# A change to a kernel

A Trainium2 kernel in Tile. Each change is traced through the code before it is run; then its result is given, and at the end why.

## The inputs

From the reference program:

~~~python
D_MODEL = 1024
BATCH = 1
SEQ = 1024
DEPTH = 1
SSD_EXPAND = 2
D_INNER = SSD_EXPAND * D_MODEL
SSD_HEAD_DIM = 64
SSD_HEADS = D_INNER // SSD_HEAD_DIM
SSD_GROUPS = 4
SSD_HEADS_PER_GROUP = SSD_HEADS // SSD_GROUPS
SSD_STATE = 128
SSD_CONV = 4
SSD_CHUNK = 128
SSD_CONV_DIM = D_INNER + 2 * SSD_GROUPS * SSD_STATE
MLA_HEADS = 16
MLA_Q_LORA = 256
MLA_KV_LORA = 128
MLA_NOPE = 64
MLA_ROPE = 32
MLA_QK_DIM = MLA_NOPE + MLA_ROPE
MLA_V_DIM = 64
MLA_WIDTH = MLA_HEADS * MLA_V_DIM
ROPE_THETA = 10000.0
ATTN_Q_BLOCK = 128
D_FF = 2816
FFN_CONV = 3
NORM_EPS = 1e-6
OFF_Z = D_INNER
OFF_XBC = OFF_Z + SSD_CONV_DIM
OFF_DT = OFF_XBC + SSD_HEADS
OFF_QA = OFF_DT + MLA_Q_LORA
OFF_KVA = OFF_QA + MLA_KV_LORA
OFF_KR = OFF_KVA + MLA_ROPE
IN_COLS = OFF_KR + 2 * D_MODEL
kernel_name = "hybrid_ssd_mla_gated_convffn"
~~~

The reference program's inputs, by name, type and shape:

~~~text
x: float32 [1, 1024, 1024]
norm_mix_g: float32 [1, 1024]
w_in: float32 [1, 1024, 7616]
conv_ssd_w: float32 [1, 4, 3072]
conv_ssd_b: float32 [1, 3072]
dt_bias: float32 [1, 32]
a_log: float32 [1, 32]
d_skip: float32 [1, 32]
ssd_norm_g: float32 [1, 2048]
w_ssd_proj: float32 [1, 2048, 1024]
q_a_norm_g: float32 [1, 256]
w_uq: float32 [1, 256, 1536]
kv_a_norm_g: float32 [1, 128]
w_ukv: float32 [1, 128, 2048]
q_norm_g: float32 [1, 96]
k_norm_g: float32 [1, 96]
w_mla_proj: float32 [1, 1024, 1024]
gate_b: float32 [1, 2048]
w_o: float32 [1, 1024, 1024]
norm_ffn_g: float32 [1, 1024]
w_up: float32 [1, 1024, 5632]
conv_ffn_w: float32 [1, 3, 5632]
conv_ffn_b: float32 [1, 5632]
w_down: float32 [1, 2816, 1024]
~~~

## The kernel

This version passes the check below. Parts that the changes do not touch are left out, as marked.

~~~python
from contextlib import ExitStack
import numpy as np
import concourse.bass as bass
import concourse.tile as tile
from concourse import mybir
from concourse._compat import with_exitstack
F32 = mybir.dt.float32
F32R = mybir.dt.float32r
I32 = mybir.dt.int32
AF = mybir.ActivationFunctionType
ALU = mybir.AluOpType
AX = mybir.AxisListType
PSUM = bass.MemoryType.PSUM
P = 128
T = 1024
NT = T // P
D = 1024
KD = D // P
EPS = 1e-6
NEG = -1.0e30
HEADS = 32
GROUPS = 4
MH = 16
FFT = 22
QSCALE = 96.0 ** -0.5
CG_MIX = 0
CG_CONVW = CG_MIX + 8
CG_CONVB = CG_CONVW + 24 * 4
CG_GATEB = CG_CONVB + 24
CG_SSDG = CG_GATEB + 16
CG_DSKIP = CG_SSDG + 16
CG_QA = CG_DSKIP + 16
CG_KVA = CG_QA + 2
CG_QG = CG_KVA + 1
CG_KG = CG_QG + 1
CG_FFNG = CG_KG + 1
CG_FW = CG_FFNG + 8
CG_FB = CG_FW + 44 * 3
CG_DTB = CG_FB + 44
CG_ALOG = CG_DTB + 32
CG_QR = CG_ALOG + 32
CG_KR = CG_QR + 32
NCOL = CG_KR + 32
CC_ID = 0
CC_TRI = CC_ID + 128
CC_ONE = CC_TRI + 128
NCON = CC_ONE + 128
PACE = (
# ... lines 49 to 58 left out
WARM = 16
@with_exitstack
def tile_hybrid_layer(ctx: ExitStack, tc: tile.TileContext, x, cols, cons, w_main, w_small, w_uq, w_ukv,
                      w_ssd, w_mla, w_o, w_up, w_down, out, pace=PACE):
    nc = tc.nc
    V, S, G, PE = nc.vector, nc.scalar, nc.gpsimd, nc.tensor
    const = ctx.enter_context(tc.tile_pool(name="const", bufs=1))
    dram = ctx.enter_context(tc.tile_pool(name="dram", bufs=1, space=bass.MemoryType.DRAM))
    wpool = ctx.enter_context(tc.tile_pool(name="wpool", bufs=2))
    lt = ctx.enter_context(tc.tile_pool(name="lt", bufs=3))
    hp = ctx.enter_context(tc.tile_pool(name="hp", bufs=16))
    pl = ctx.enter_context(tc.tile_pool(name="pl", bufs=2, space=PSUM))
    ac_d = dram.tile([HEADS, T], F32, name="ac_d")
    at_d = dram.tile([D, T], F32, name="at_d")
    l_d = dram.tile([MH, T], F32, name="l_d")
    y_d = dram.tile([2 * D, T], F32, name="y_d")
    z_d = dram.tile([2 * D, T], F32, name="z_d")
    g_d = dram.tile([2 * D, T], F32, name="g_d")
    m_d = dram.tile([D, T], F32, name="m_d")
    x2_d = dram.tile([T, D], F32, name="x2_d")
    cl = const.tile([P, NCOL], F32, name="cl")
    cn = const.tile([P, NCON], F32, name="cn")
# ... lines 81 to 83 left out
    hgb = const.tile([P, 16], F32, name="hgb")
    hds = const.tile([P, 16], F32, name="hds")
    qg = const.tile([P, 1], F32, name="qg")
    dtt = const.tile([P, NT, HEADS], F32, name="dtt")
    dte = const.tile([P, NT, HEADS], F32, name="dte")
    acum = const.tile([P, NT, HEADS], F32, name="acum")
    cdec = const.tile([P, NT, HEADS], F32, name="cdec")
    def col(c):
        return cl[:, c:c + 1]
    def hs_(half):
        return slice(half * 512, half * 512 + 512)
    def rsqrt_mean(dst, ss, n):
        w = dst.shape[1]
        v = const.tile([P, 32], F32, name="rsv", bufs=1)[:, 0:w]
        a = const.tile([P, 32], F32, name="rsa", bufs=1)[:, 0:w]
        V.tensor_scalar(v, ss, 1.0 / n, EPS, op0=ALU.mult, op1=ALU.add)
        V.tensor_scalar(dst.bitcast(I32), v.bitcast(I32), 1, None, op0=ALU.logical_shift_right)
        V.tensor_scalar(dst.bitcast(I32), dst.bitcast(I32), -1.0, float(0x5F3759DF), op0=ALU.mult, op1=ALU.add)
        for _ in range(3):
            V.scalar_tensor_tensor(a, dst, -0.5, v, op0=ALU.mult, op1=ALU.mult)
            V.tensor_tensor(a, a, dst, op=ALU.mult)
            V.scalar_tensor_tensor(dst, a, 1.5, dst, op0=ALU.add, op1=ALU.mult)
    def split(raw, hi, lo, eng=None):
        S.copy(hi, raw)
        (eng or V).tensor_sub(lo, raw, hi.bitcast(F32))
    w_eng = [G]
    def load_split(src, n, hi, lo):
        raw = wpool.tile([P, 512], F32, name="wraw", bufs=2)[:, 0:n]
        nc.sync.dma_start(out=raw, in_=src)
        split(raw, hi, lo, w_eng[0])
    def load_w(src, shape):
        hi = wpool.tile(shape, F32R, name="whi")
        lo = wpool.tile(shape, F32R, name="wlo")
        n = shape[1] // 2
        for j in range(2):
            s = slice(j * n, (j + 1) * n)
            flat = "p a b -> p (a b)"
            load_split(src[:, s, :].rearrange(flat), 512, hi[:, s, :].rearrange(flat), lo[:, s, :].rearrange(flat))
        return hi, lo
    def mm3(ps, a, b, first, last, **more):
        (ah, al), (bh, bl) = a, b
        PE.matmul(ps, lhsT=ah, rhs=bh, start=first, stop=False, **more)
        PE.matmul(ps, lhsT=ah, rhs=bl, start=False, stop=False, **more)
        PE.matmul(ps, lhsT=al, rhs=bh, start=False, stop=last, **more)
    def act_tile():
        return hp.tile([P, 2, 512], F32R, name="h")
    def load_act(src, r0, s):
        raw = lt.tile([P, 512], F32, name="lt")
        nc.sync.dma_start(out=raw, in_=src[r0:r0 + P, s])
        t = act_tile()
        split(raw, t[:, 0, :], t[:, 1, :])
        return t
    def steps(ws, acts, ps, ks, n):
        for k in ks:
            hi, lo = ws[k // KD]
            mm3(ps, (hi[:, k % KD, :], lo[:, k % KD, :]), (acts[k][:, 0, :], acts[k][:, 1, :]), k == 0, k == n - 1)
            yield True
    def lin_tile():
        return pl.tile([P, 512], F32, name="lin")
    def drain(gens):
        for g in gens:
            for _ in g:
                pass
    background = []
    places = [0]
    def advance(n):
        while n > 0 and background:
            r = next(background[0], None)
            if r is None:
                background.pop(0)
            elif not r:
                return
            else:
                n -= 1
    def fill():
        i = places[0]
        places[0] += 1
        advance(int(pace[i], 36) if i < len(pace) else 0)
    def flush(left=0):
        while len(background) > left:
            for _ in background[0]:
                assert _
            background.pop(0)
    def norm(tiles, outs, pool, ss=None, junk=None, group=1):
        for i0 in range(0, 4, group):
            st = pool.tile([P, 4, group], F32, name="nst")
            for i in range(group):
                if ss is not None:
                    V.tensor_reduce(st[:, 0, i:i + 1], ss[:, i0 + i, :], axis=AX.X, op=ALU.add)
                elif i % 2:
                    V.scalar_tensor_tensor(junk[1], tiles[i0 + i], 1.0, tiles[i0 + i], op0=ALU.mult, op1=ALU.mult,
                                           accum_out=st[:, 0, i:i + 1])
                else:
                    S.activation(junk[0], tiles[i0 + i], AF.Square, accum_out=st[:, 0, i:i + 1])
                yield
            v, r, a = st[:, 1, :], st[:, 2, :], st[:, 3, :]
            V.tensor_scalar(v, st[:, 0, :], 1.0 / D, EPS, op0=ALU.mult, op1=ALU.add)
            V.tensor_scalar(r.bitcast(I32), v.bitcast(I32), 1, None, op0=ALU.logical_shift_right)
            V.tensor_scalar(r.bitcast(I32), r.bitcast(I32), -1.0, float(0x5F3759DF), op0=ALU.mult, op1=ALU.add)
            yield
            for _ in range(3):
                V.scalar_tensor_tensor(a, r, -0.5, r, op0=ALU.mult, op1=ALU.mult)
                V.tensor_tensor(a, a, v, op=ALU.mult)
                V.scalar_tensor_tensor(r, a, 1.5, r, op0=ALU.add, op1=ALU.mult)
                yield
            for i in range(group):
                if ss is None and i % 2:
                    S.activation(outs[i0 + i], tiles[i0 + i], AF.Copy, scale=r[:, i:i + 1])
                else:
                    V.tensor_scalar(outs[i0 + i], tiles[i0 + i], r[:, i:i + 1], None, op0=ALU.mult)
                yield
    def transposed(tiles, k, gcol, psp, name="tps"):
        ps = psp.tile([P, 512], F32, name=name)
        for i in range(4):
            PE.transpose(ps[:, i * P:(i + 1) * P], tiles[i][:, k * P:(k + 1) * P], ident)
        t = act_tile()
        S.activation(t[:, 0, :], ps, AF.Copy, scale=col(gcol + k))
        V.scalar_tensor_tensor(t[:, 1, :], ps, col(gcol + k), t[:, 0, :].bitcast(F32),
                               op0=ALU.mult, op1=ALU.subtract)
        return t
    mctx = ctx.enter_context(ExitStack())
    mp = mctx.enter_context(tc.tile_pool(name="mp", bufs=1))
    qah = mp.tile([P, 2, T], F32R, name="qah")
    qal = mp.tile([P, 2, T], F32R, name="qal")
    kvh = mp.tile([P, T], F32R, name="kvh")
    kvl = mp.tile([P, T], F32R, name="kvl")
    krr = mp.tile([P, NT, 32], F32, name="krr")
    krs = mp.tile([P, NT], F32, name="krs")
    rq = mp.tile([P, 4, NT, 16], F32, name="rq")
    h = [[], []]
    at = []
    gate0 = []
    def gate_tile(ct):
        w = gate0[0] if ct == 0 else load_w(w_main[40 + ct], [P, KD, P])
        for half in range(2):
            while len(h[half]) < KD:
                yield False
            ps = lin_tile()
            yield from steps([w], h[half], ps, range(KD), KD)
            gt = lt.tile([P, 512], F32, name="lt")
            S.activation(gt, ps, AF.Tanh, bias=hgb[:, ct:ct + 1], scale=0.5)
            nc.sync.dma_start(out=g_d[ct * P:(ct + 1) * P, hs_(half)], in_=gt)
    def z_tiles(*cts):
        ws = [load_w(w_main[ct], [P, KD, P]) for ct in cts]
        for half in range(2):
            for w, ct in zip(ws, cts):
# ... lines 230 to 234 left out
                zt = lt.tile([P, 512], F32, name="lt")
# ... lines 236 to 240 left out
    bp = bctx.enter_context(tc.tile_pool(name="bp", bufs=1))
    bps = bctx.enter_context(tc.tile_pool(name="bps", bufs=2, space=PSUM))
    with tc.tile_pool(name="ap", bufs=2) as apool, tc.tile_pool(name="bls", bufs=4, space=PSUM) as bls:
        sm = bp.tile([P, NT, 448], F32, name="sm")
        sq = sm.rearrange("p a b -> p (a b)")
        sq = [sq[:, 1536:2560], sq[:, 2560:3584]]
        xs = [apool.tile([P, D], F32, name="xt", bufs=8) for _ in range(NT)]
        ws = [(bp.tile([P, 2, 448], F32R, name="shi", bufs=4), bp.tile([P, 2, 448], F32R, name="slo", bufs=4))
# ... lines 249 to 254 left out
        def small_load(k):
            raws.append(apool.tile([P, 448], F32, name="wsraw", bufs=3) if k % 5 > 1 else
                        wpool.tile([P, 512], F32, name="wraw", bufs=2)[:, 0:448])
            nc.sync.dma_start(out=raws[k], in_=w_small[:, k, :])
# ... lines 259 to 263 left out
        def small_split(k):
            hi, lo = ws[k // 2]
            S.copy(hi[:, k % 2, :], raws[k])
            G.tensor_sub(lo[:, k % 2, :], raws[k], hi[:, k % 2, :].bitcast(F32))
            if k + 5 < KD:
                small_load(k + 5)
        ss = bp.tile([P, 2, NT], F32, name="lss")
        def small(half, k, banks):
            hi, lo = ws[k // 2]
            for i in range(4):
                tk = slice(i * P, (i + 1) * P)
                mm3(banks[i][:, :448], (h[half][k][:, 0, tk], h[half][k][:, 1, tk]), (hi[:, k % 2, :], lo[:, k % 2, :]),
                    k == 0, k == KD - 1)
        for _ in range(WARM):
            PE.transpose(bps.tile([P, 512], F32, name="tps")[:, 0:P], ident, ident)
        n0, n1 = [norm(xs[i:i + 4], xs[i:i + 4], apool, junk=sq, group=4) for i in (0, 4)]
        for _ in range(4):
# ... lines 281 to 283 left out
        for half in range(2):
            tiles = xs[4 * half:4 * half + 4]
            banks = [bls.tile([P, 512], F32, name="bl") for _ in range(4)]
# ... lines 287 to 307 left out
            for i in range(4):
                t = 4 * half + i
                S.copy(sm[:, t, :], banks[i][:, :448])
                junk = bp.tile([P, 384], F32, name="ljunk", bufs=1)
# ... lines 312 to 318 left out
    rr = bp.tile([P, 2, NT], F32, name="lrr")
    rsqrt_mean(rr[:, 0, :], ss[:, 0, :], 256)
    rsqrt_mean(rr[:, 1, :], ss[:, 1, :], 128)
    for half in range(2):
# ... lines 323 to 327 left out
    for half in range(2):
        for b in range(3):
            fill()
            ps = bps.tile([P, 512], F32, name="tps")
# ... lines 332 to 338 left out
    bq = bctx.enter_context(tc.tile_pool(name="bq", bufs=1))
    tabs = bq.tile([P, 256], F32, name="tabs")
# ... lines 341 to 343 left out
    rk = bq.tile([P, 4, NT, 16], F32, name="rk")
# ... lines 345 to 352 left out
    sq = bq.tile([P, NT, 32], F32, name="krsq")
    V.tensor_tensor(sq, kr, kr, op=ALU.mult)
    V.tensor_reduce(krs, sq, axis=AX.X, op=ALU.add)
    tmp = bq.tile([P, NT, 16], F32, name="krtmp")
# ... lines 357 to 362 left out
    v = bq.tile([P, NT, HEADS], F32, name="dv")
    e = bq.tile([P, NT, HEADS], F32, name="de")
    u = bq.tile([P, NT, HEADS], F32, name="du")
# ... lines 366 to 368 left out
    V.tensor_tensor(e, e, v, op=ALU.min)
    S.activation(e, e, AF.Exp)
    V.tensor_scalar(u, e, 2.0, None, op0=ALU.add)
    V.reciprocal(u, u)
    V.tensor_tensor(e, e, u, op=ALU.mult)
    V.tensor_tensor(u, e, e, op=ALU.mult)
# ... lines 375 to 377 left out
    V.scalar_tensor_tensor(dtt, dtt, 1.0, e, op0=ALU.add, op1=ALU.mult)
    V.tensor_scalar(v, v, 0.0, None, op0=ALU.max)
    V.scalar_tensor_tensor(dtt, dtt, 2.0, v, op0=ALU.mult, op1=ALU.add)
    ea = bq.tile([P, HEADS], F32, name="ea")
# ... lines 382 to 385 left out
    ps = bps.tile([P, 512], F32, name="tps")
    PE.matmul(ps[:, 0:256], lhsT=tri, rhs=va, start=True, stop=True)
    S.copy(acum.rearrange("p t h -> p (t h)"), ps[:, 0:256])
    ps = bps.tile([P, 512], F32, name="tps")
    PE.matmul(ps[:, 0:256], lhsT=ones, rhs=va, start=True, stop=True)
    tot = bq.tile([P, NT * HEADS], F32, name="tot")
# ... lines 392 to 395 left out
    V.tensor_scalar(dtt, dtt, 0.5, None, op0=ALU.mult)
    V.scalar_tensor_tensor(dte.rearrange("p t h -> p (t h)"), tot, 0.25, dtt.rearrange("p t h -> p (t h)"),
                           op0=ALU.mult, op1=ALU.mult)
    act_ = bq.tile([HEADS, T], F32, name="act_")
    for half in range(2):
        fill()
        ps = bps.tile([P, 512], F32, name="tps")
# ... lines 403 to 407 left out
    with tc.tile_pool(name="cp", bufs=2) as cp, tc.tile_pool(name="pss", bufs=4, space=PSUM) as pss, \
            tc.tile_pool(name="psv", bufs=2, space=PSUM) as psv:
        negw = cp.tile([P, 512], F32, name="negw", bufs=1)
        nc.sync.dma_start(out=negw, in_=cons[:, NCON + 256:NCON + 768])
        negt = cp.tile([P, P], F32, name="negt", bufs=1)
        V.tensor_scalar(negt, tri, -NEG, NEG, op0=ALU.mult, op1=ALU.add)
        nid = cp.tile([P, P], F32R, name="nid", bufs=1)
        V.tensor_scalar(nid, ident, -1.0, None, op0=ALU.mult)
        mcol = [cp.tile([P, 100], F32R, name=f"mc{hd}", bufs=1) for hd in range(2)]
# ... lines 417 to 420 left out
        def qkv_steps(pr):
            lo = cp.tile([P, 640], F32R, name="wql", bufs=1)
            hi = cp.tile([P, 640], F32R, name="wqh", bufs=1)
            load_split(w_uq[pr].rearrange("p k n -> p (k n)"), 384, hi[:, 0:384], lo[:, 0:384])
            load_split(w_ukv[pr], 256, hi[:, 384:640], lo[:, 384:640])
            vt = cp.tile([P, NT, 128], F32, name="vt")
            halves = []
            qkv[pr] = (halves, vt)
            for half in range(2):
                qk = cp.tile([P, 4, 4, 97], F32, name="qk")
# ... lines 431 to 433 left out
                ss = cp.tile([P, 4, 4], F32, name="qss")
                for t in range(4):
# ... lines 436 to 444 left out
                    if t % 2:
                        t2 = slice(t - 1, t + 1)
                        sqt = cp.tile([P, 512], F32, name="sqt", bufs=1)
# ... lines 448 to 457 left out
                rr = cp.tile([P, 4, 4], F32, name="qrr")
                rsqrt_mean(rr.rearrange("p t h -> p (t h)"), ss.rearrange("p t h -> p (t h)"), 96)
                for hd in range(2):
# ... lines 461 to 468 left out
                    ra = cp.tile([P, 4, 16], F32, name="ra")
                    rb = cp.tile([P, 4, 16], F32, name="rb")
# ... lines 471 to 477 left out
        def bank():
            return pss.tile([P, 512], F32, name="s")
        def qk_transposed(pr, half, hd, kind):
            qk = qkv[pr][0][half]
            g = (qg if kind == "q" else col(CG_KG))[0:97]
            ps = bank()
            for i in range(4):
                PE.transpose(ps[0:97, i * P:(i + 1) * P], qk[:, i, hd if kind == "q" else 2 + hd, :], ident)
            th = cp.tile([97, 512], F32R, name=f"{kind}h{half}")
            tl = cp.tile([97, 512], F32R, name=f"{kind}l{half}")
            S.activation(th, ps[0:97], AF.Copy, scale=g)
            V.scalar_tensor_tensor(tl, ps[0:97], g, th.bitcast(F32), op0=ALU.mult, op1=ALU.subtract)
            qkvT[pr, half, hd, kind] = (th, tl)
        def maxima(pr, half, hd):
            qh = qkvT[pr, half, hd, "q"][0]
            nm = cp.tile([P, 2, 4], F32, name="nm")
# ... lines 494 to 518 left out
        def key_block(pr, half, j, hd, accs):
# ... lines 520 to 528 left out
            e = cp.tile([P, 512], F32, name="e", bufs=6)
            S.activation(e[:, c0:512], ps[:, 0:w], AF.Exp)
            if j == 0:
                accs.append(cp.tile([P, 512], F32, name="acc"))
# ... lines 533 to 536 left out
        def values(pr, j, es, c0, pv, first, last):
            vt = qkv[pr][1]
            for hd in range(2):
                PE.matmul(pv[hd * 64:(hd + 1) * 64, c0:512], lhsT=vt[:, j, hd * 64:(hd + 1) * 64],
                          rhs=es[hd][:, c0:512], start=first, stop=last)
        def output(pr, half, accs, pv):
            ao = cp.tile([P, 512], F32, name="ao", bufs=1)
# ... lines 544 to 549 left out
            lr = cp.tile([P, 512], F32, name="e", bufs=6)
# ... lines 551 to 554 left out
        def chain(*gens):
            for g in gens:
                yield from g
        def transposes(pr, half):
            for kind in ("k", "q"):
                for hd in range(2):
                    qk_transposed(pr, half, hd, kind)
                    yield
        def both(pr, half):
            a, b = maxima(pr, half, 0), maxima(pr, half, 1)
            for _ in range(5):
                for g in (a, b):
                    next(g, None)
                    yield
        SIDE = [[1, 1, 1, 1, 1, 1, 1, 1, 2, 2, 2, 2], [1] * 10 + [0] * 1 + [2] * 7 + [0] * 6]
        def attention():
# ... lines 571 to 575 left out
            def value_step():
                pr, half, j, es, pv, accs = queue.pop(0)
                last = j == 4 * half + 3
                values(pr, j, es, max(0, j - 4 * half) * P, pv, j == 0, last)
                if last:
                    fill()
                    output(pr, half, accs, pv)
            for pr in range(npair):
                for half in range(2):
# ... lines 585 to 591 left out
                    def aside():
                        for _ in range(next(todo)):
                            fill()
                            next(side, None)
                    pv = psv.tile([P, 512], F32, name="pv")
# ... lines 597 to 616 left out
        ls = cp.tile([P, 512], F32, name="e", bufs=6)[:, 0:P]
# ... lines 618 to 623 left out
    with tc.tile_pool(name="dp", bufs=2) as dp, tc.tile_pool(name="psx", bufs=1, space=PSUM) as psx, \
            tc.tile_pool(name="psy", bufs=1, space=PSUM) as psy:
        chan = {}
        finished = [0]
        def conv_tile(ct):
            w = load_w(w_main[16 + ct], [P, KD, P])
            raw = dp.tile([P, T + 3], F32, name="craw")
            G.memset(raw[:, 0:3], 0.0)
            c = dp.tile([P, T], F32, name="chan", bufs=12)
            chan[ct] = c
            for half in range(2):
# ... lines 635 to 644 left out
                th = lt.tile([P, 512], F32, name="lt")
                S.activation(th, c[:, s], AF.Tanh, scale=0.5)
                V.scalar_tensor_tensor(c[:, s], th, 1.0, c[:, s], op0=ALU.add, op1=ALU.mult)
        def conv_group(g):
            for j, c in enumerate((16 + g, 20 + g, 4 * g, 4 * g + 1, 4 * g + 2, 4 * g + 3)):
                while j > 1 and finished[0] < g - 1:
                    yield False
                yield from conv_tile(c)
        def ssd_inputs(g, c):
# ... lines 654 to 656 left out
            abc = dp.tile([P, 8, P], F32, name="abc")
            nc.sync.dma_start(out=abc, in_=ac_d[hs, cs].partition_broadcast(P))
            xp = psx.tile([P, 512], F32, name="xp")
            for j in range(4):
                PE.transpose(xp[:, j * P:(j + 1) * P], xs[j][:, cs], ident)
            sp = psx.tile([P, 512], F32, name="sp")
# ... lines 663 to 665 left out
            sm = dp.tile([P, P], F32, name="sm_")
            V.scalar_tensor_tensor(sm, sp[:, 0:P], 0.25, tri, op0=ALU.mult, op1=ALU.mult)
            seg = dp.tile([P, 8, P], F32, name="seg")
# ... lines 669 to 674 left out
            xdt = dp.tile([P, 512], F32, name="xdt")
# ... lines 676 to 678 left out
            if c < NT - 1:
                xde = dp.tile([P, 512], F32, name="xde")
                V.tensor_tensor(xde.rearrange("p (h d) -> p h d", d=64), xv,
                                dte[:, c, hs].unsqueeze(2).broadcast_to([P, 8, 64]), op=ALU.mult)
                bt = dp.tile([P, P], F32, name="bt")
# ... lines 684 to 688 left out
        def ssd_state(g, c, inp, st):
            hs = slice(8 * g, 8 * g + 8)
            _, _, _, xde, bt = inp
            sn = psx.tile([P, 512], F32, name="sn")
            PE.matmul(sn, lhsT=bt, rhs=xde, start=True, stop=True)
            nst = dp.tile([P, 512], F32, name="st", bufs=3)
# ... lines 695 to 701 left out
        def ssd_output(g, c, inp, st):
            abc, seg, xdt, _, _ = inp
            cs = slice(c * P, (c + 1) * P)
            yp = psy.tile([P, 512], F32, name="yp", bufs=2)
# ... lines 706 to 734 left out
        def ssd_finish(g):
            xs = [chan[4 * g + j] for j in range(4)]
            sums = []
            for half in range(2):
                s = hs_(half)
                sqs = dp.tile([P, 512], F32, name="sqs")
                sums.append(sqs)
                for j in range(4):
                    r0 = (4 * g + j) * P
                    zt = dp.tile([P, 512], F32, name="zt")
# ... lines 745 to 748 left out
                    else:
                        sq = dp.tile([P, 512], F32, name="sq_", bufs=1)
# ... lines 751 to 754 left out
            for half in range(2):
                np_ = psy.tile([P, 512], F32, name="np_")
# ... lines 757 to 759 left out
                rr = dp.tile([P, 4], F32, name="grr")
# ... lines 761 to 763 left out
            for half in range(2):
                s = hs_(half)
                np_ = psy.tile([P, 512], F32, name="np_")
# ... lines 767 to 781 left out
        def normalize(k):
            raw = dp.tile([P, T], F32, name="nat", bufs=1)
            rb = dp.tile([P, T], F32, name="rb", bufs=1)
            nc.sync.dma_start(out=raw, in_=at_d[k * P:(k + 1) * P, :])
            for hd in range(2):
                nc.sync.dma_start(out=rb[64 * hd:64 * hd + 64, :], in_=l_d[2 * k + hd, :].partition_broadcast(64))
            G.tensor_tensor(raw, raw, rb, op=ALU.mult)
            nc.sync.dma_start(out=at_d[k * P:(k + 1) * P, :], in_=raw)
        def mla_tiles():
            at1 = []
            for half in range(2):
                s = hs_(half)
                for ct in range(8):
# ... lines 795 to 797 left out
                    gt = dp.tile([P, 512], F32, name="gm", bufs=1)
# ... lines 799 to 806 left out
        def first_ssd_tile():
            ws = [load_w(w_ssd[0, kp], [P, KD, P]) for kp in range(2)]
            ps = lin_tile()
            head.append(ps)
            for k in range(4, 12):
                ya0[k] = load_act(y_d, k * P, hs_(0))
            yield from steps(ws, ya0, ps, range(12), 16)
            while ya0[15] is None:
                yield False
            yield from steps(ws, ya0, ps, range(12, 16), 16)
# ... lines 817 to 836 left out
        for _ in fin:
# ... lines 838 to 840 left out
    psd = uctx.enter_context(tc.tile_pool(name="psd", bufs=6, space=PSUM))
    upctx = uctx.enter_context(ExitStack())
    up = upctx.enter_context(tc.tile_pool(name="up", bufs=1))
    tpctx = ExitStack()
    class Pair:
        pass
    def w_raw(q):
        q.r1 = up.tile([P, KD, P], F32, name="ur1", bufs=2)
        q.r2 = up.tile([P, KD, P], F32, name="ur2", bufs=2)
        nc.sync.dma_start(out=q.r1, in_=w_up[q.j])
        nc.sync.dma_start(out=q.r2, in_=w_up[FFT + q.j])
    def bank6():
        return psd.tile([P, 512], F32, name="dps")
    BQ = {n: [None] * 4 for n in ("11", "21", "22", "t1", "t2", "t3", "t4")}
    with tc.tile_pool(name="ep", bufs=2) as ep:
        x2b = []
        with tc.tile_pool(name="em", bufs=2) as em:
            x2ss = []
            def h2_raw(k, half):
                big = x2b[half]
                ps = bank6()
                for i in range(4):
                    PE.transpose(ps[:, i * P:(i + 1) * P], big[:, i, k * P:(k + 1) * P], ident)
                v = big[:, :, k * P:(k + 1) * P]
                p3 = ps.rearrange("p (i c) -> p i c", c=P)
                if half:
                    S.activation(v, p3, AF.Copy, scale=col(CG_FFNG + k))
                else:
                    V.tensor_scalar(v, p3, col(CG_FFNG + k), None, op0=ALU.mult)
                return v
            def quarter(name, i, v, t, eng):
                hi, lo = [t[:, n, :].rearrange("p (i c) -> p i c", c=P) for n in range(2)]
                S.copy(hi, v)
                eng.tensor_sub(lo, v, hi.bitcast(F32))
                BQ[name][i] = t
            pairs = [Pair() for _ in range(3)]
            for j, q in enumerate(pairs):
                q.j = j
            for half in range(2):
                if half:
                    w_raw(pairs[0])
                    w_raw(pairs[1])
# ... lines 883 to 885 left out
                for ct in range(8):
                    gt = em.tile([P, 512], F32, name="gt")
                    nc.scalar.dma_start(out=gt, in_=g_d[ct * P:(ct + 1) * P, s])
                    mt = em.tile([P, 512], F32, name="mt")
# ... lines 890 to 897 left out
                    m = em.tile([P, 2, 512], F32R, name="m", bufs=8)
# ... lines 899 to 904 left out
                big = ep.tile([P, 4, D], F32, name="x2")
# ... lines 906 to 909 left out
                sq4 = ep.tile([P, 4, 4], F32, name="sq4")
                x2ss.append(sq4)
                nq = 0
                for cq in range(4):
                    banks = [bank6() for _ in range(4)]
                    qs = slice(cq * 256, (cq + 1) * 256)
                    for kp in range(2):
                        wh, wl = load_w(w_o[cq, kp], [P, 4, 256])
                        for i in range(4):
                            ps = banks[i][:, 0:256]
                            tk = slice(i * P, (i + 1) * P)
                            for k in range(4):
                                m = ms[4 * kp + k]
                                mm3(ps, (m[:, 0, tk], m[:, 1, tk]), (wh[:, k, :], wl[:, k, :]),
                                    kp == 0 and k == 0, kp == 1 and k == 3)
                            if kp:
                                V.tensor_tensor(big[:, i, qs], ps, big[:, i, qs], op=ALU.add)
                                junk = em.tile([P, 256], F32, name="junk", bufs=1)
# ... lines 928 to 936 left out
        tp = tpctx.enter_context(tc.tile_pool(name="tp", bufs=12, side="right"))
        a_d = dram.tile([FFT * P, T], F32, name="a_d")
        flat = "p a b -> p (a b)"
        ux = [None]
        def w_pair(q, hl=None):
            j = q.j
            if hl is None:
                q.a = load_w(w_up[j], [P, KD, P])
            else:
                q.a = hl
                for n in range(2):
                    c = slice(n * 512, n * 512 + 512)
                    load_split(w_up[j][:, 4 * n:4 * n + 4, :].rearrange(flat), 512,
                               hl[0].rearrange(flat)[:, c], hl[1].rearrange(flat)[:, c])
        def w_tiles(n, wide=True):
            if n < 2:
                return wpool.tile([P, KD, P], F32R, name="whi"), wpool.tile([P, KD, P], F32R, name="wlo")
            if ux[0] is None:
                return w_tiles(0)
            k = KD if wide else 4
            return (ux[0].tile([P, k, P], F32R, name=f"xhi{n}", bufs=1), ux[0].tile([P, k, P], F32R, name=f"xlo{n}", bufs=1))
        def w_split(raw, hl, eng):
            hi, lo = [t[:, 0:raw.shape[1], :].rearrange(flat) for t in hl]
            r = raw.rearrange(flat)
            S.copy(hi, r)
            eng.tensor_sub(lo, r, hi.bitcast(F32))
            return hl
        def w_first(q):
            q.a = w_split(q.r1, w_tiles(0), G)
        def w_sums(q):
            q.s = up.tile([P, KD, P], F32, name="us", bufs=1)
            G.tensor_tensor(q.s[:, 0:4, :], q.r2[:, 0:4, :], q.r2[:, 4:8, :], op=ALU.add)
            G.tensor_tensor(q.s[:, 4:8, :], q.s[:, 0:4, :], q.r1[:, 0:4, :], op=ALU.subtract)
            G.tensor_tensor(q.r2[:, 0:4, :], q.r1[:, 0:4, :], q.r2[:, 0:4, :], op=ALU.subtract)
            G.tensor_tensor(q.r1[:, 4:8, :], q.r1[:, 4:8, :], q.s[:, 4:8, :], op=ALU.subtract)
        def w_second(q):
            q.b = w_split(q.s, w_tiles(1), G)
        def w_third(q):
            q.c = w_split(q.r2, w_tiles(2), V)
        def w_fourth(q):
            q.d = w_split(q.r1[:, 4:8, :], w_tiles(3, False), V)
        def product(ps, hl, c0, name, first, last):
            hi, lo = hl
            for i in range(4):
                b = BQ[name][i]
                mm3(ps, (hi[:, c0 + i, :], lo[:, c0 + i, :]), (b[:, 0, :], b[:, 1, :]), first and i == 0, last and i == 3,
                    skip_group_check=True)
                yield True
        def p12(q, x=None):
            q.x = x or lin_tile()
            q.y = bank6()
            yield from product(q.x, q.a, 0, "11", True, True)
            yield from product(q.y, q.a, 4, "21", True, True)
        def gate_row(q):
            q.ug = up.tile([P, T + 2], F32, name="ug", bufs=2)
            G.memset(q.ug[:, 0:2], 0.0)
        def c11(q):
            s1 = lt.tile([P, 512], F32, name="lt")
            S.copy(s1, q.x)
            V.tensor_tensor(q.ug[:, 2:514], q.y, s1, op=ALU.add)
        def p5(q):
            q.z = bank6()
            drain([product(q.z, q.b, 0, "t1", True, True)])
        def p6(q):
            drain([product(q.x, q.b, 4, "t2", False, True)])
            q.s2 = lt.tile([P, 512], F32, name="lt")
            S.copy(q.s2, q.x)
            q.q = lt.tile([P, 512], F32, name="lt")
            V.tensor_tensor(q.q, q.z, q.s2, op=ALU.add)
        def p7(q):
            q.y = bank6()
            drain([product(q.y, q.c, 0, "t3", True, True)])
        def c22(q):
            q.uv = ux[0].tile([P, T + 2], F32, name="uv", bufs=2)
            G.memset(q.uv[:, 0:2], 0.0)
            V.tensor_tensor(q.uv[:, 514:1026], q.y, q.q, op=ALU.add)
        def conv(q, kind, u):
            c = ux[0].tile([P, T], F32, name=f"uc{kind}", bufs=2 - kind)
            ct = kind * FFT + q.j
            cw = CG_FW + 3 * ct
            S.activation(c, u[:, 2:T + 2], AF.Identity, bias=col(CG_FB + ct), scale=col(cw + 2))
            for k in range(2):
                V.scalar_tensor_tensor(c, u[:, k:k + T], col(cw + k), c, op0=ALU.mult, op1=ALU.add)
            return c
        def p3(q):
            drain([product(q.z, q.d, 0, "22", False, True)])
            V.tensor_tensor(q.ug[:, 514:1026], q.z, q.s2, op=ALU.add)
            q.gate = conv(q, 0, q.ug)
            S.activation(q.gate, q.gate, AF.Silu)
        def p4(q):
            drain([product(q.y, q.c, 4, "t4", False, True)])
            V.tensor_tensor(q.uv[:, 2:514], q.y, q.s2, op=ALU.add)
        def value(q):
            c = conv(q, 1, q.uv)
            V.tensor_tensor(q.gate, q.gate, c, op=ALU.mult)
            nc.sync.dma_start(out=a_d[q.j * P:(q.j + 1) * P, :], in_=q.gate)
        x1 = [x2b[1][:, i, :] for i in range(4)]
        n1 = norm(x1, x1, ep, x2ss[1], group=4)
        q0, q1, q2 = pairs
        w_pair(q0)
        w_pair(q1)
        w_pair(q2, [act_tile().rearrange("p a (b c) -> p (a b) c", c=P) for _ in range(2)])
        for q in (q0, q1):
            gate_row(q)
        drain([n1])
        w_sums(q0)
        background += [p12(q0), p12(q1), p12(q2, bank6())]
        advance(12)
        b = {}
        for i in range(4):
            b[1, i], b[2, i] = x2b[0][:, :, i * P:(i + 1) * P], x2b[0][:, :, (i + 4) * P:(i + 5) * P]
            b[3, i] = h2_raw(i, 1)
            advance(1)
            V.tensor_tensor(b[1, i], b[3, i], b[1, i], op=ALU.subtract)
            quarter("t1", i, b[1, i], tp.tile([P, 2, 512], F32R, name="tq"), G if i % 2 else V)
            if i == 1:
                c11(q0)
        w_second(q0)
        w_sums(q1)
        for i in range(4):
            b[4, i] = h2_raw(i + 4, 1)
            advance(1)
            V.tensor_tensor(b[1, i], b[4, i], b[1, i], op=ALU.subtract)
            quarter("t2", i, b[1, i], act_tile(), G if i % 2 else V)
        flush()
        c11(q1)
        w_second(q1)
        for q in (q0, q1):
            p5(q)
        for i in range(4):
            V.tensor_tensor(b[3, i], b[4, i], b[3, i], op=ALU.subtract)
            quarter("t3", i, b[3, i], tp.tile([P, 2, 512], F32R, name="tq"), G if i % 2 else V)
        for q in (q0, q1):
            p6(q)
            q.c = w_split(q.r2, w_tiles(0), V)
        for i in range(4):
            V.tensor_tensor(b[2, i], b[2, i], b[1, i], op=ALU.subtract)
            quarter("t4", i, b[2, i], tp.tile([P, 2, 512], F32R, name="tq"), G if i % 2 else V)
        for i in range(4):
            quarter("22", i, b[4, i], act_tile(), G if i % 2 else V)
        for q in (q0, q1):
            p7(q)
    ux[0] = upctx.enter_context(tc.tile_pool(name="ux", bufs=1))
    for q in (q0, q1):
        c22(q)
        p4(q)
        w_fourth(q)
    gate_row(q2)
    w_raw(q2)
    for q in (q0, q1):
        p3(q)
        value(q)
    c11(q2)
    w_sums(q2)
    w_second(q2)
    w_third(q2)
    w_fourth(q2)
    q = q2
    rows = "p a b -> p (a b)"
    first = []
    def first_acts(k):
        raw = up.tile([P, KD, P], F32, name=f"ur{1 + k % 2}", bufs=2).rearrange(rows)
        nc.sync.dma_start(out=raw, in_=a_d[k * P:(k + 1) * P, :])
        first.append([tp.tile([P, 2, 512], F32R, name="tq").rearrange(rows) for _ in range(2)])
        split(raw, *first[k])
# ... lines 1102 to 1134 left out
    with tc.tile_pool(name="fp", bufs=6) as fp:
        for ch in range(2):
            banks = [bank6() if t < 6 else lin_tile() for t in range(NT)]
            xrs = []
            for kp in range(FFT // 2):
                wh, wl = load_w(w_down[ch, kp], [P, 2, 512])
                if kp == FFT // 2 - 2:
                    for t in range(NT):
                        xrs.append(fp.tile([P, 512], F32, name="xr", bufs=8))
                        nc.sync.dma_start(out=xrs[t], in_=x2_d[t * P:(t + 1) * P, ch * 512:(ch + 1) * 512])
                pair = []
                for k in range(2 * kp, 2 * kp + 2):
# ... lines 1147 to 1149 left out
                    ar = fp.tile([P, T], F32, name="ar")
                    nc.sync.dma_start(out=ar, in_=a_d[k * P:(k + 1) * P, :])
                    hi = hp.tile([P, T], F32R, name="h")
                    lo = hp.tile([P, T], F32R, name="h")
# ... lines 1154 to 1168 left out
    for n, ins in enumerate(nc.cur_bb.bb.instructions):
        if ins.engine == mybir.EngineType.PE or n < start_end and ins.engine != mybir.EngineType.SP:
            if ins.engine in prev:
                tc.add_manual_dep(ins, prev[ins.engine], mybir.DependencyInfo(
                    mybir.DependencyClass.NoSync, mybir.DependencyReason.DATA), reason="order")
            prev[ins.engine] = ins.name
def _tiles(w):
    k, n = w.shape
    return np.ascontiguousarray(w.reshape(k // P, P, n // P, P).transpose(2, 1, 0, 3))
def _cols(v):
    return v.reshape(-1, P).T
# ... lines 1180 to 1186 left out
    def qk_col(g):
        return np.concatenate([g[:64], np.ones(64, f)])[:, None]
    def row(v):
        return np.broadcast_to(v[None, :], (P, v.shape[0]))
# ... lines 1191 to 1211 left out
        np.eye(P, dtype=f),
# ... lines 1213 to 1228 left out
    r["w_up"] = _tiles(a["w_up"][0])
    r["w_down"] = np.ascontiguousarray(a["w_down"][0].reshape(11, 2, P, 2, 512).transpose(3, 0, 2, 1, 4))
    return r
def kernel(**inputs):
# ... lines 1233 to 1236 left out
    for name, v in _layout(inputs).items():
        arrays[f"in_{name}"] = v
        args.append(nc.dram_tensor(f"in_{name}", v.shape, F32, kind="ExternalInput").ap())
    o = nc.dram_tensor("out_0", (T, D), F32, kind="ExternalOutput").ap()
# ... lines 1241 to 1245 left out
~~~

## The check

Each version is built for the chip and then run in the instruction-level simulator with its race detector on. The run must end, and the outputs must be finite and agree with the reference within bounds. A version can fail by a data race, a semaphore race, a deadlock, NaN or inf, wrong values, a read of memory that it has not written, or a refusal by the build. The simulator fills memory that was never written with NaN and refuses most reads of bytes that still belong to an earlier tile. Tile gives a tile its slot at its first write; tiles of one tag take their slots in the order in which the code first writes them, while other ready work may be reordered; a deadlock over slots is found when the kernel is built.

## Change 1, to the kernel above

~~~diff
--- before.py
+++ after.py
@@ -164,7 +164,7 @@
             for _ in background[0]:
                 assert _
             background.pop(0)
-    def norm(tiles, outs, pool, ss=None, junk=None, group=1):
+    def norm(tiles, outs, pool, ss=None, junk=None, group=1, alternate=None):
         for i0 in range(0, 4, group):
             st = pool.tile([P, 4, group], F32, name="nst")
             for i in range(group):
@@ -187,7 +187,7 @@
                 V.scalar_tensor_tensor(r, a, 1.5, r, op0=ALU.add, op1=ALU.mult)
                 yield
             for i in range(group):
-                if ss is None and i % 2:
+                if (ss is None if alternate is None else alternate) and i % 2:
                     S.activation(outs[i0 + i], tiles[i0 + i], AF.Copy, scale=r[:, i:i + 1])
                 else:
                     V.tensor_scalar(outs[i0 + i], tiles[i0 + i], r[:, i:i + 1], None, op0=ALU.mult)
@@ -842,6 +842,8 @@
     upctx = uctx.enter_context(ExitStack())
     up = upctx.enter_context(tc.tile_pool(name="up", bufs=1))
     tpctx = ExitStack()
+    flat = "p a b -> p (a b)"
+    ux = [None]
     class Pair:
         pass
     def w_raw(q):
@@ -849,6 +851,32 @@
         q.r2 = up.tile([P, KD, P], F32, name="ur2", bufs=2)
         nc.sync.dma_start(out=q.r1, in_=w_up[q.j])
         nc.sync.dma_start(out=q.r2, in_=w_up[FFT + q.j])
+    def w_tiles(n, wide=True):
+        if n < 2:
+            return wpool.tile([P, KD, P], F32R, name="whi"), wpool.tile([P, KD, P], F32R, name="wlo")
+        k = KD if wide else 4
+        return (ux[0].tile([P, k, P], F32R, name=f"xhi{n}", bufs=1), ux[0].tile([P, k, P], F32R, name=f"xlo{n}", bufs=1))
+    def w_split(raw, hl, eng):
+        hi, lo = [t[:, 0:raw.shape[1], :].rearrange(flat) for t in hl]
+        r = raw.rearrange(flat)
+        S.copy(hi, r)
+        eng.tensor_sub(lo, r, hi.bitcast(F32))
+        return hl
+    def w_first(q):
+        q.a = w_split(q.r1, w_tiles(0), G)
+    def w_sums(q, t=None):
+        q.st = t or up.tile([P, KD, P], F32R, name="us", bufs=1)
+        q.s = q.st.bitcast(F32)
+        G.tensor_tensor(q.s[:, 0:4, :], q.r2[:, 0:4, :], q.r2[:, 4:8, :], op=ALU.add)
+        G.tensor_tensor(q.s[:, 4:8, :], q.s[:, 0:4, :], q.r1[:, 0:4, :], op=ALU.subtract)
+        G.tensor_tensor(q.r2[:, 0:4, :], q.r1[:, 0:4, :], q.r2[:, 0:4, :], op=ALU.subtract)
+        G.tensor_tensor(q.r1[:, 4:8, :], q.r1[:, 4:8, :], q.s[:, 4:8, :], op=ALU.subtract)
+    def w_second(q, eng=None):
+        q.b = w_split(q.s, w_tiles(1), eng or G)
+    def w_third(q):
+        q.c = w_split(q.r2, w_tiles(2), V)
+    def w_fourth(q, n=3):
+        q.d = w_split(q.r1[:, 4:8, :], w_tiles(n, n == 2), V)
     def bank6():
         return psd.tile([P, 512], F32, name="dps")
     BQ = {n: [None] * 4 for n in ("11", "21", "22", "t1", "t2", "t3", "t4")}
@@ -876,10 +904,13 @@
             pairs = [Pair() for _ in range(3)]
             for j, q in enumerate(pairs):
                 q.j = j
+            q0, q1, q2 = pairs
+            def hp_tiles():
+                return [act_tile().rearrange("p a (b c) -> p (a b) c", c=P) for _ in range(2)]
             for half in range(2):
                 if half:
-                    w_raw(pairs[0])
-                    w_raw(pairs[1])
+                    w_raw(q0)
+                    w_raw(q1)
                 s = hs_(half)
                 ya = ya0 if half == 0 else [load_act(y_d, k * P, s) for k in range(16)]
                 ms = []
@@ -915,6 +946,16 @@
                     qs = slice(cq * 256, (cq + 1) * 256)
                     for kp in range(2):
                         wh, wl = load_w(w_o[cq, kp], [P, 4, 256])
+                        if half and (cq, kp) in ((2, 0), (2, 1)):
+                            q = pairs[kp]
+                            q.a = w_split(q.r1, hp_tiles(), V)
+                            w_sums(q, act_tile().rearrange("p a (b c) -> p (a b) c", c=P) if kp else None)
+                        if half and (cq, kp) == (3, 0):
+                            q2.a = hp_tiles()
+                            for n in range(2):
+                                c = slice(n * 512, n * 512 + 512)
+                                load_split(w_up[2][:, 4 * n:4 * n + 4, :].rearrange(flat), 512,
+                                           q2.a[0].rearrange(flat)[:, c], q2.a[1].rearrange(flat)[:, c])
                         for i in range(4):
                             ps = banks[i][:, 0:256]
                             tk = slice(i * P, (i + 1) * P)
@@ -936,45 +977,6 @@
                         nc.sync.dma_start(out=x2_d[i * P:(i + 1) * P, :], in_=big[:, i, :])
         tp = tpctx.enter_context(tc.tile_pool(name="tp", bufs=12, side="right"))
         a_d = dram.tile([FFT * P, T], F32, name="a_d")
-        flat = "p a b -> p (a b)"
-        ux = [None]
-        def w_pair(q, hl=None):
-            j = q.j
-            if hl is None:
-                q.a = load_w(w_up[j], [P, KD, P])
-            else:
-                q.a = hl
-                for n in range(2):
-                    c = slice(n * 512, n * 512 + 512)
-                    load_split(w_up[j][:, 4 * n:4 * n + 4, :].rearrange(flat), 512,
-                               hl[0].rearrange(flat)[:, c], hl[1].rearrange(flat)[:, c])
-        def w_tiles(n, wide=True):
-            if n < 2:
-                return wpool.tile([P, KD, P], F32R, name="whi"), wpool.tile([P, KD, P], F32R, name="wlo")
-            if ux[0] is None:
-                return w_tiles(0)
-            k = KD if wide else 4
-            return (ux[0].tile([P, k, P], F32R, name=f"xhi{n}", bufs=1), ux[0].tile([P, k, P], F32R, name=f"xlo{n}", bufs=1))
-        def w_split(raw, hl, eng):
-            hi, lo = [t[:, 0:raw.shape[1], :].rearrange(flat) for t in hl]
-            r = raw.rearrange(flat)
-            S.copy(hi, r)
-            eng.tensor_sub(lo, r, hi.bitcast(F32))
-            return hl
-        def w_first(q):
-            q.a = w_split(q.r1, w_tiles(0), G)
-        def w_sums(q):
-            q.s = up.tile([P, KD, P], F32, name="us", bufs=1)
-            G.tensor_tensor(q.s[:, 0:4, :], q.r2[:, 0:4, :], q.r2[:, 4:8, :], op=ALU.add)
-            G.tensor_tensor(q.s[:, 4:8, :], q.s[:, 0:4, :], q.r1[:, 0:4, :], op=ALU.subtract)
-            G.tensor_tensor(q.r2[:, 0:4, :], q.r1[:, 0:4, :], q.r2[:, 0:4, :], op=ALU.subtract)
-            G.tensor_tensor(q.r1[:, 4:8, :], q.r1[:, 4:8, :], q.s[:, 4:8, :], op=ALU.subtract)
-        def w_second(q):
-            q.b = w_split(q.s, w_tiles(1), G)
-        def w_third(q):
-            q.c = w_split(q.r2, w_tiles(2), V)
-        def w_fourth(q):
-            q.d = w_split(q.r1[:, 4:8, :], w_tiles(3, False), V)
         def product(ps, hl, c0, name, first, last):
             hi, lo = hl
             for i in range(4):
@@ -997,10 +999,13 @@
         def p5(q):
             q.z = bank6()
             drain([product(q.z, q.b, 0, "t1", True, True)])
-        def p6(q):
+        def p6(q, sums=True):
             drain([product(q.x, q.b, 4, "t2", False, True)])
             q.s2 = lt.tile([P, 512], F32, name="lt")
             S.copy(q.s2, q.x)
+            if sums:
+                both_sums(q)
+        def both_sums(q):
             q.q = lt.tile([P, 512], F32, name="lt")
             V.tensor_tensor(q.q, q.z, q.s2, op=ALU.add)
         def p7(q):
@@ -1030,65 +1035,89 @@
             c = conv(q, 1, q.uv)
             V.tensor_tensor(q.gate, q.gate, c, op=ALU.mult)
             nc.sync.dma_start(out=a_d[q.j * P:(q.j + 1) * P, :], in_=q.gate)
-        x1 = [x2b[1][:, i, :] for i in range(4)]
-        n1 = norm(x1, x1, ep, x2ss[1], group=4)
-        q0, q1, q2 = pairs
-        w_pair(q0)
-        w_pair(q1)
-        w_pair(q2, [act_tile().rearrange("p a (b c) -> p (a b) c", c=P) for _ in range(2)])
+        strict = len(nc.cur_bb.bb.instructions)
+        w_second(q0, V)
+        bh, bl = w_tiles(1)
+        q1.b = bh, bl
+        S.copy(bh.rearrange(flat), q1.s.rearrange(flat))
         for q in (q0, q1):
             gate_row(q)
-        drain([n1])
-        w_sums(q0)
+        x1 = [x2b[1][:, i, :] for i in range(4)]
+        drain([norm(x1, x1, ep, x2ss[1], group=4, alternate=True)])
+        V.tensor_sub(bl.rearrange(flat), q1.s.rearrange(flat), bh.rearrange(flat).bitcast(F32))
         background += [p12(q0), p12(q1), p12(q2, bank6())]
-        advance(12)
+        advance(9)
         b = {}
+        late = []
+        def low(left=0):
+            while len(late) > left:
+                lo, v, hi, name, i, t = late.pop(0)
+                V.tensor_sub(lo, v, hi.bitcast(F32))
+                BQ[name][i] = t
+        def job(name, i, v, t, minuend=None, subtrahend=None):
+            if minuend is not None:
+                V.tensor_tensor(v, minuend, subtrahend, op=ALU.subtract)
+            hi, lo = [t[:, n, :].rearrange("p (i c) -> p i c", c=P) for n in range(2)]
+            S.copy(hi, v)
+            late.append((lo, v, hi, name, i, t))
+            low(1)
+        def tq():
+            return tp.tile([P, 2, 512], F32R, name="tq")
         for i in range(4):
             b[1, i], b[2, i] = x2b[0][:, :, i * P:(i + 1) * P], x2b[0][:, :, (i + 4) * P:(i + 5) * P]
-            b[3, i] = h2_raw(i, 1)
-            advance(1)
-            V.tensor_tensor(b[1, i], b[3, i], b[1, i], op=ALU.subtract)
-            quarter("t1", i, b[1, i], tp.tile([P, 2, 512], F32R, name="tq"), G if i % 2 else V)
-            if i == 1:
+        b[3, 0] = h2_raw(0, 1)
+        advance(2)
+        for k in range(1, 9):
+            if k < 8:
+                b[3 + k // 4, k % 4] = h2_raw(k, 1)
+                advance(2)
+            i = (k - 1) % 4
+            if k < 5:
+                job("t1", i, b[1, i], tq(), b[3, i], b[1, i])
+            else:
+                job("t2", i, b[1, i], act_tile(), b[4, i], b[1, i])
+            if k == 2:
                 c11(q0)
-        w_second(q0)
-        w_sums(q1)
-        for i in range(4):
-            b[4, i] = h2_raw(i + 4, 1)
-            advance(1)
-            V.tensor_tensor(b[1, i], b[4, i], b[1, i], op=ALU.subtract)
-            quarter("t2", i, b[1, i], act_tile(), G if i % 2 else V)
+            if k == 5:
+                c11(q1)
+        low()
         flush()
-        c11(q1)
-        w_second(q1)
         for q in (q0, q1):
             p5(q)
         for i in range(4):
-            V.tensor_tensor(b[3, i], b[4, i], b[3, i], op=ALU.subtract)
-            quarter("t3", i, b[3, i], tp.tile([P, 2, 512], F32R, name="tq"), G if i % 2 else V)
-        for q in (q0, q1):
-            p6(q)
-            q.c = w_split(q.r2, w_tiles(0), V)
+            job("t3", i, b[3, i], tq(), b[4, i], b[3, i])
+        low()
+        q0.c = w_split(q0.r2, (q0.st, q1.st), V)
+        job("t4", 0, b[2, 0], tq(), b[2, 0], b[1, 0])
+        p6(q0)
+        q1.c = w_split(q1.r2, w_tiles(0), V)
+        job("t4", 1, b[2, 1], tq(), b[2, 1], b[1, 1])
+        p6(q1, False)
+        for i in range(2, 4):
+            job("t4", i, b[2, i], tq(), b[2, i], b[1, i])
+        low()
+        p7(q0)
+        p7(q1)
         for i in range(4):
-            V.tensor_tensor(b[2, i], b[2, i], b[1, i], op=ALU.subtract)
-            quarter("t4", i, b[2, i], tp.tile([P, 2, 512], F32R, name="tq"), G if i % 2 else V)
-        for i in range(4):
-            quarter("22", i, b[4, i], act_tile(), G if i % 2 else V)
-        for q in (q0, q1):
-            p7(q)
+            job("22", i, b[4, i], act_tile())
+        low()
     ux[0] = upctx.enter_context(tc.tile_pool(name="ux", bufs=1))
-    for q in (q0, q1):
-        c22(q)
-        p4(q)
-        w_fourth(q)
+    c22(q0)
+    both_sums(q1)
+    w_fourth(q0)
+    p4(q0)
+    c22(q1)
+    w_fourth(q1, 2)
+    p4(q1)
+    strict_end = len(nc.cur_bb.bb.instructions)
     gate_row(q2)
     w_raw(q2)
+    w_sums(q2)
+    w_second(q2, V)
     for q in (q0, q1):
         p3(q)
         value(q)
     c11(q2)
-    w_sums(q2)
-    w_second(q2)
     w_third(q2)
     w_fourth(q2)
     q = q2
@@ -1167,7 +1196,8 @@
     uctx.close()
     prev = {}
     for n, ins in enumerate(nc.cur_bb.bb.instructions):
-        if ins.engine == mybir.EngineType.PE or n < start_end and ins.engine != mybir.EngineType.SP:
+        if ins.engine == mybir.EngineType.PE or \
+                (n < start_end or strict <= n < strict_end) and ins.engine != mybir.EngineType.SP:
             if ins.engine in prev:
                 tc.add_manual_dep(ins, prev[ins.engine], mybir.DependencyInfo(
                     mybir.DependencyClass.NoSync, mybir.DependencyReason.DATA), reason="order")
~~~

### Trace

1. The hunks in order.
 - `norm` gains `alternate`, which picks the engine of its scaling loop.
 - `w_tiles`, `w_split`, `w_sums`, `w_second`, `w_third` and `w_fourth` move up. `us` becomes F32R, viewed as F32 through `q.st.bitcast(F32)`. `w_fourth` takes `n`.
 - `hp_tiles` is added: two tiles of tag `h` (pool `hp`, 16 slots).
 - In half 1, q0.a, q1.a, q2.a and q1's sums move into `h` tiles at (2,0), (2,1) and (3,0).
 - `w_pair` is removed, and so is the `ux[0] is None` fallback.
 - `p6` is split, with `both_sums` apart.
 - The t1/t2/t3/t4/22 schedule is rewritten with `job` and `low`. `q0.c` goes into `(q0.st, q1.st)`.
 - The tail is reordered around `c22`, `w_fourth` and `p4`.
 - Trace-order edges now also cover every engine but SP between `strict` and `strict_end`.

2. `norm`. Does `alternate=True` with `ss` given read something unset? The sums still come from `V.tensor_reduce`; only the scaling goes to `S.activation` with `scale=r[:, i:i + 1]` for i = 1 and 3. A per-partition scale is a legal ScalarE operand, and `r` is written by the three iterations before it. Closed.

3. `background`. Three `p12` generators give 8 steps each, 24 in all. `advance(9)`, then 2 after `h2_raw(0, 1)`, makes 11; k=1 gives 13, k=2 gives 15. `c11(q0)` at k=2 needs 8 steps, which are issued. At k=5 the count is 21, and `c11(q1)` needs 16. k=7 would reach 25, so all 24 are issued and `flush` only clears the list. Counts hold.

4. PSUM tag `dps`, 6 slots. q2.x, q0.y, q1.y and q2.y hold four, and the `h2_raw` banks rotate in two. `c11(q0)` and `c11(q1)` free two. Then z0, z1, y0 and y1 join q2.x and q2.y: six. No seventh is asked for before `p4` and `p3`. `lin` has two slots, for q0.x and q1.x. Closed.

5. Tag `lt`, 3 slots. The two `s1` tiles of `c11` end early. Then come q0.s2, q0.q and q1.s2, which fill all three. The fourth, q1.q, is written in `both_sums(q1)` and needs q0.q released. q0.q is last read in `V.tensor_tensor(q.uv[:, 514:1026], q.y, q.q, op=ALU.add)` of `c22(q0)`, which the code places just before `both_sums(q1)`. That placement closes it.

6. Tags `whi`/`wlo`, 2 slots each. q0.b and q1.b take both after the last `w_o` tiles. `q1.c = w_split(q1.r2, w_tiles(0), V)` needs one back: q0.b is last read in `p6(q0)`, whose matmuls precede it and read t2 and q0.b. Closed.

7. Are `q0.st` and `q1.st` free to overwrite? q0.s is read by `w_second(q0, V)`, and q1.s by the copy into `bh` and the `V.tensor_sub(bl...)`; all precede `q0.c = w_split(...)`. The hardware type is F32R, as the matmul operands need. As data this is sound. It does, however, extend the life of `q1.st`.

8. Where does `q1.st` live? `w_sums(q, act_tile().rearrange(...) if kp else None)`: for kp=1 it is an `h` tile. As q0.c's low half it is read in `p7(q0)` through `product(q.y, q.c, 0, "t3", ...)`, and in `p4(q0)` through `product(q.y, q.c, 4, "t4", False, True)`. Its slot therefore returns only after `p4(q0)`.

9. Count of tag `h`. The quarters "11" and "21" are 4 + 4 tiles; the lines that write them are left out. They are written before `tp` opens, since p12 reads them, and `tp` has 12 slots, exactly t1, t3 and t4 (4 each). The remaining four names, 11, 21, t2 and 22, are 16 tiles, exactly `bufs=16`; t2 and 22 visibly use `act_tile()`. There are 22 pairs and only three are handled in the printed part, so 11 and 21 are still needed by the rest and stay live; the loop over the rest lies in left-out lines.
 - Before t2: 8 (11, 21) + 2 (q0.a) + 2 (q1.a) + 1 (q1.st) + 2 (q2.a) = 15.
 - t2[0] takes slot 16. t2[1] and t2[2] take q0.a's two, freed by `p12(q0)`. t2[3] takes one of q1.a's.
 - 22[0] takes q1.a's other slot, and 22[1] and 22[2] take q2.a's two.
 - Live now: 8 + 4 + 3 + q1.st = 16. 22[3] has only `q1.st`'s slot to come.

10. Can `p4(q0)` finish before the first write of 22[3]? That write is `S.copy(hi, v)` in `job("22", 3, b[4, 3], act_tile())`. In the code it comes before `c22(q0)` and `p4(q0)`.
 - `p4(q0)` accumulates into `q.y`, which `c22(q0)` must first read: its add of `q.y` and `q.q` wants the t3 product without t4. So the matmuls wait on that VectorE add.
 - The add is traced after `low()`, which issues `V.tensor_sub(lo, v, hi.bitcast(F32))` for 22[3]. Both lie in `strict <= n < strict_end`, so the added edges keep VectorE in that order.
 - That subtraction reads `hi` of 22[3], written by the `S.copy` that waits for a slot.
 - The slot comes from `q1.st`, released only after the matmuls of `p4(q0)`.
 The cycle is closed: copy of 22[3] → subtraction → `c22(q0)` → `p4(q0)` → release of `q1.st` → copy of 22[3].

11. Could reordering break it? The strict range covers ScalarE and VectorE here, and PE is in trace order always. Also `q.uv` is a tile of `ux`, opened after `ep` closes. Another slot would have to come from 11, 21, t2 or 22, all of which have later readers. Had "11" and "21" been kept outside `hp`, eight slots would be spare; the left-out lines decide that, but the 12 + 16 sizes match the 28 quarters exactly.

12. Remaining places. `w_fourth(q1, 2)` makes `xhi2`/`xlo2` full width, and `w_third(q2)` takes them after `p3(q1)`. `w_sums(q2)` takes `us` after `p4(q0)`. `w_raw(q2)` takes q0's raw tiles after their splits. `G.tensor_tensor` in `w_sums` touches SBUF only; the Trainium skill says GpSimd cannot access PSUM, and no operand here is there. No value fault appears.

13. Weighing: arithmetic, banks and the other tags hold. Tag `h` runs one slot short at 22[3], because q0.c's low half keeps `q1.st` until `p4(q0)`, which the strict VectorE order puts behind 22[3]. Given the count of step 9 this is met on every schedule, and such a slot deadlock is found when the kernel is built. The forecast is a deadlock, with the residual doubt on the unseen lines that place "11" and "21".

Verdict before the run: it deadlocks (chance of passing: 17 in 100).

### Result

The version deadlocked.

~~~text
DeadlockException: Deadlock detected!
Tile ug_15932 (needed by I-15933, InstMemset from kernel.py::994) is waiting for a slot of tag 'ug' (without tag= or offset=, a tile's tag is its name) of pool 'up' (bufs=2); all of that tag's slots are held by ug_15564, ug_15566.
Tile ur1_15934 (needed by I-15936, InstDMACopy from kernel.py::852) is waiting for a slot of tag 'ur1' (without tag= or offset=, a tile's tag is its name) of pool 'up' (bufs=2); all of that tag's slots are held by ur1_14130, ur1_14134.
Tile wraw_18807 (needed by I-18808, InstDMACopy from kernel.py::112) is waiting for a slot of tag 'wraw' (without tag= or offset=, a tile's tag is its name) of pool 'wpool' (bufs=2); all of that tag's slots are held by wraw_18749, wraw_18753.
Tile us_15938 (needed by I-15939, InstTensorTensor from kernel.py::870) is waiting for a slot of tag 'us' (without tag= or offset=, a tile's tag is its name) of pool 'up' (bufs=1); all of that tag's slots are held by us_15270.
Tile ur2_16145 (needed by I-16147, InstDMACopy from kernel.py::853) is waiting for a slot of tag 'ur2' (without tag= or offset=, a tile's tag is its name) of pool 'up' (bufs=2); all of that tag's slots are held by ur2_15935, ur2_16007.
Tile h_15882 (needed by I-15883, InstTensorCopy from kernel.py::1061) is waiting for a slot of tag 'h' (without tag= or offset=, a tile's tag is its name) of pool 'hp' (bufs=16); all of that tag's slots are held by h_14952, h_14985, h_15036, h_15077, h_15124, h_15157, h_15208, h_15249, h_15337, h_15713, h_15732, h_15745, h_15749, h_15874, h_15876, h_15879.
If the tiles on a line above must be live at the same time, raise bufs= for their tag or give some of them another tag.
  line 1271, in kernel: with tile.TileContext(nc) as tc:
~~~

## Trying a fix

Step 10 found it. Tile h_15882 of the message is 22[3], waiting at line 1061. Among the 16 holders, h_15337 is likely q1.st, kept as q0.c's low half; its release needs p4(q0). The low half needs another home, without enlarging a pool.

~~~diff
--- before.py
+++ after.py
@@ -1088,10 +1088,10 @@
             job("t3", i, b[3, i], tq(), b[4, i], b[3, i])
         low()
-        q0.c = w_split(q0.r2, (q0.st, q1.st), V)
         job("t4", 0, b[2, 0], tq(), b[2, 0], b[1, 0])
         p6(q0)
-        q1.c = w_split(q1.r2, w_tiles(0), V)
+        q0.c = w_split(q0.r2, (q0.st, wpool.tile([P, KD, P], F32R, name="wlo")), V)
         job("t4", 1, b[2, 1], tq(), b[2, 1], b[1, 1])
         p6(q1, False)
+        q1.c = w_split(q1.r2, w_tiles(0), V)
         for i in range(2, 4):
             job("t4", i, b[2, i], tq(), b[2, i], b[1, i])
~~~

With q1.st free after the subtraction into bl, tag h needs 15 slots for 11, 21, t2 and the first three of 22, so 22[3] gets the sixteenth. Tag wlo passes from q0.b to q0.c after p6(q0) and from q1.b to q1.c after p6(q1); q2.b follows p4(q0). No pool grows. What remains is a second fault in the reordered tail or in left-out lines. Chance of passing: 80 in 100.

The patched version was refused by the build.

~~~text
DOES NOT COMPILE: [INTERNAL_ERROR] [NCC_INLA001] Unhandled exception with message: === BIR verification failed ===
Reason: Instruction output is consumed by FP32r matmult I-15850 but is not rounded to FP32r
Instruction: I-15271
Opcode: TensorTensor
Instruction Source: (TensorTensor: I-15271)Source Kernel "kernel:"File "kernel.py",line 870
Output index: 0
Argument AP:
Access Pattern: [[1024,128],[1,512]]
Offset: 0
Memory Location: {us_15270}@SB<0,133088>(128x4096)#Internal DebugInfo: <us_15270||[128, 8, 128]>
[cut]
~~~

### A second try, on top of the first

The slot deadlock no longer shows; the build now reports another fault that it hid, and the first patch fell short by keeping q0.st as a matmul operand. The message, cut at its end, names I-15271 at line 870, a TensorTensor that writes us_15270 and is not rounded to FP32r, though matmul I-15850 consumes that tile. Line 870 is the first sum of w_sums: it writes through q.s, the F32 view that change 1 lays over the F32R tile q.st, 512 columns from offset 0. The split into q0.c then writes its high half into q0.st, and p7(q0) and p4(q0) hand that tile to the array. Rounding the sums themselves would lose the low part that w_second needs. The high half therefore needs a tile with only F32R writers, the free whi slot. q1.st held the same slip and already left q0.c.

~~~diff
--- before.py
+++ after.py
@@ -1090,5 +1090,5 @@
         job("t4", 0, b[2, 0], tq(), b[2, 0], b[1, 0])
         p6(q0)
-        q0.c = w_split(q0.r2, (q0.st, wpool.tile([P, KD, P], F32R, name="wlo")), V)
+        q0.c = w_split(q0.r2, w_tiles(0), V)
         job("t4", 1, b[2, 1], tq(), b[2, 1], b[1, 1])
         p6(q1, False)
~~~

Neither sums tile reaches a matmul any more, and every writer of a whi or wlo tile has an F32R output. Both tags pass from q0.b to q0.c after p6(q0) and from q1.b to q1.c after p6(q1); q2.b takes q0.c's pair after p4(q0). No space is added. The risk is another refusal or race that the build has not reached yet. Chance of passing: 85 in 100.

The patched version passed the check.

The second run confirms both cures together, in the simulator only, as the patched version was not run on a chip. It did not test alone the move of `q1.c` behind `p6(q1, False)`. The patches cure the slot fault. What the build refused was not a wrong value: the split's `S.copy` overwrites all of `q0.st` before a matmul reads it, and the build still counts the earlier sums among its writers. The two patches together give up reusing the two sums tiles for q0.c, whose split now waits for `p6(q0)`; apart from the move of `q1.c`, the rest of the change stays. The first try's count of 15 rests on left-out lines for "11" and "21".

## Why change 1 failed

Two rules decide the case. By the check's text, a tile gets its slot at its first write, so one of its tag's `bufs` must come free without waiting on that write. By the second message, a TensorTensor that writes a tile that an FP32r matmul consumes must round its output to FP32r, and a `bitcast(F32)` view of an F32R tile does not.

Before the change the splits into `q0.c` and `q1.c` both used `w_tiles(0)`, each after its own `p6`, and the sums lay in an F32 tile that only `w_second` split.

On a chip. The build stops while the instructions are being ordered, so no program exists and nothing reaches a chip.

The trace in hindsight. Steps 8 to 10 decided the first fault: they name the tag, the waiting tile and the cycle, and their count 8 + 4 + 3 + 1 = 16 agrees with the 16 holders listed.

Step 7 missed the second fault. It took the F32R type of `q0.st` as enough for a matmul operand, but `w_sums` writes that tile through `q.s`, its F32 view, and the build refused it. Its sentence that the reuse is sound as data holds.

Step 1 is false where it says "q2.a and q1's sums move into `h` tiles": q2.a was already in `act_tile()` pairs through `w_pair(q2, ...)`; only its place changed.

Step 9 rested on left-out lines for "11" and "21". Eight holders, `h_14952` to `h_15249`, numbered below `us_15270`, bear out its count of them. Its reason "since p12 reads them" proves no place before `tp`.

Step 3 is false where it says that `flush` only clears the list: the `advance(2)` at k=7 has a step left after the 24th, so it already pops the last generator. The counts are not affected.

To carry over. When a tile is reused for a second purpose, recount its tag with the longer life, at each first write of that tag that falls within it. Where new order edges fix an engine's trace order, check whether the reader that frees the slot stands behind that write. If the second purpose is a matmul operand, check the output type of every earlier writer too.
